# A change to a kernel

A Trainium2 kernel in raw Bass. Each change is traced through the code before it is run; then its result is given, and at the end why.

## The inputs

From the reference program:

~~~python
D_MODEL = 1024
BATCH = 1
SEQ = 128
DEPTH = 2
DEC_BATCH = 1
DEC_SEQ = 256
PAST_LEN = 128
GRID_W = 64
N_A_LAYERS = (DEPTH + 1) // 2
N_C_LAYERS = DEPTH // 2
MIX_W = D_MODEL
A_W = MIX_W // 2
HD_A = 64
H_A = A_W // HD_A
W_LORA = 64
A_LORA = 64
G_LORA = 128
A_COLS = 3 * A_W + 2 * W_LORA + 2 * A_LORA + G_LORA
B_W = MIX_W - A_W
H_B = 4
GD_B = B_W // H_B
CHUNK = 128
AB_COLS = A_COLS + 2 * B_W
CONV_W = 31
CONV_HALF = CONV_W // 2
N_KEYS = 128
N_EXPERTS = N_KEYS * N_KEYS
PEER_HEADS = 8
PEER_TOPK = 16
D_QUERY = 256
D_HALF = D_QUERY // 2
PEER_BLOCK = 128
EPS = 1e-6
LN_EPS = 1e-5
GN_EPS = 64e-5
kernel_name = 'hybrid_rwkv7_gmlp_conformer_peer_dit_step'
~~~

The reference program's inputs, by name, type and shape:

~~~text
x_prompt: float32 [1, 128, 1024]
x_sample: float32 [1, 256, 1024]
state_rwkv: float32 [1, 1, 2, 8, 64, 64]
c: float32 [1, 1024]
c_ctx: float32 [1024]
w_mod: float32 [2, 1024, 6144]
b_mod: float32 [2, 6144]
norm1: float32 [2, 1024]
norm2: float32 [2, 1024]
norm_f: float32 [1024]
w_in_ab: float32 [1, 1024, 2944]
mu_a: float32 [1, 1920]
w0: float32 [1, 2, 512]
w2: float32 [1, 2, 64, 512]
a0: float32 [1, 2, 512]
a2: float32 [1, 2, 64, 512]
g2: float32 [1, 128, 512]
k_k: float32 [1, 512]
k_a: float32 [1, 512]
r_k: float32 [1, 512]
lnx_g: float32 [1, 512]
lnx_b: float32 [1, 512]
lnv_g: float32 [1, 512]
lnv_b: float32 [1, 512]
w_s: float32 [1, 4, 128, 128]
b_s: float32 [1, 4, 128]
w_out_ab: float32 [1, 1024, 1024]
w_pw1: float32 [1, 1024, 2048]
b_pw1: float32 [1, 2048]
conv_k: float32 [1, 31, 1024]
conv_b: float32 [1, 1024]
lnc_g: float32 [1, 1024]
lnc_b: float32 [1, 1024]
w_pw2: float32 [1, 1024, 1024]
b_pw2: float32 [1, 1024]
w_query: float32 [2, 1024, 2048]
sub_keys: float32 [2, 2, 128, 128]
expert_u: float32 [2, 16384, 1024]
expert_v: float32 [2, 16384, 1024]
~~~

## The kernel

This version passes the check below. Parts that the changes do not touch are left out, as marked.

~~~python
from contextlib import ExitStack
import numpy as np
import concourse.bass as bass
from concourse import mybir
P = 128
D = 1024
DC = D // P
T_CTX, T_LAT = 128, 256
T = T_CTX + T_LAT
GROUPS = ((0, T_CTX), (T_CTX, T))
A_W = 512
HEAD = 64
# ... lines 13 to 17 left out
TS = T + 1
# ... lines 19 to 25 left out
TAP_STEP, TAP_ROUND = 4, 4
# ... lines 27 to 40 left out
BF16 = mybir.dt.bfloat16
F16 = mybir.dt.float16
# ... lines 43 to 48 stand in the diff
    ("ident", 128), ("mean_d", 128), ("iota", 128), ("zeros", 128), ("b_mod", 96), ("norm1", 16), ("norm2", 16),
    ("norm_f", 8), ("b_pw1", 16), ("conv_k", 8 * CONV_W), ("conv_b", 8), ("lnc_g", 8), ("lnc_b", 8), ("b_pw2", 8),
    ("sk", 2 * 2 * P), ("cvec", 16), ("sel", 4),
# ... lines 52 to 58 stand in the diff
]
def offsets(entries):
# ... lines 61 to 65 left out
SM, NSMALL = offsets(SMALL)
MX, NMIXER = offsets(MIXER)
# ... lines 68 to 91 left out
class Steps:
    def __init__(self, eng, sem):
        self.eng, self.sem, self.n = eng, sem, 0
    def mark(self, ins):
        self.n += 1
        ins.then_inc(self.sem, 1)
    def settle(self):
        self.eng.wait_ge(self.sem, self.n)
    def link(self, ins):
        self.mark(ins)
        self.settle()
# ... lines 103 to 146 left out
def build_trunk(nc, x_t, small_d, mixer_d, w_tiles, e_u, e_v, y_t, s_new):
    ctx = ExitStack()
    with ctx:
        def sb(name, cols, dt=F32):
            return ctx.enter_context(nc.sbuf_tensor(name, [P, cols], dt))
        def sem(name):
            return ctx.enter_context(nc.semaphore(name))
        x_sb = sb("x_sb", DC * T)
        x3 = x_sb[:, :].rearrange("p (c t) -> p c t", t=T)
# ... lines 156 to 158 left out
        scale = sb("scale", 2 * 2 * 16)
        epsb = sb("epsb", 4)
        iota_h = sb("iota_h", P, F16)
        IN_AT = 20032
        MROW = D
        ARENA = 44096 - NMIXER - DC * T - 4
        with ExitStack() as mixers:
            h_sb = mixers.enter_context(nc.sbuf_tensor("h_sb", [P, DC * T + 4], F32))
            smallm = mixers.enter_context(nc.sbuf_tensor("smallm", [P, NMIXER], F32))
            arena = mixers.enter_context(nc.sbuf_tensor("arena", [P, ARENA], F32))
        with ExitStack() as parts:
            parts.enter_context(nc.sbuf_tensor("before_parts", [P, DC * T + 4 + NMIXER + IN_AT], F32))
            in_split = parts.enter_context(nc.sbuf_tensor("in_split", [P, IN_SPLIT * 2 * D], F32R))
            in_h = parts.enter_context(nc.sbuf_tensor("in_h", [P, 2 * DC * T], F32R))
        assert IN_AT + IN_SPLIT * 2 * D + 2 * DC * T <= ARENA - MROW
        in_hp = in_h[:, :].rearrange("p (x c t) -> p x c t", x=2, t=T)
        h3 = h_sb[:, 0:DC * T].rearrange("p (c t) -> p c t", t=T)
        split = sb("split", SPLIT * 2 * D, F32R)
# ... lines 177 to 184 left out
        hot_g = sb("hot_g", GRP * 2 * JQ, F16)
# ... lines 186 to 192 stand in the diff
            return buf[:, o + a:o + (n if b is None else b)]
# ... lines 194 to 197 left out
        scale5 = scale[:, :].rearrange("p (l n c g) -> p l n c g", l=2, n=2, g=2)
# ... lines 199 to 206 left out
        row_ready = sem("mod_rows_evacuated")
# ... lines 208 to 221 left out
        pool_init = sem("pool_init")
# ... lines 223 to 226 left out
        mod_added = sem("mod_bias_added")
# ... lines 228 to 233 stand in the diff
        zs_ready = sem("z_shifted")
        act_ready = sem("act_inputs_ready")
# ... lines 236 to 241 stand in the diff
        ex_ready = sem("exps_ready")
# ... lines 243 to 246 left out
        lt_ready = sem("lt_ready")
# ... lines 248 to 253 stand in the diff
        gm_ev = sem("gmlp_mixed_evac")
        mix_ready = sem("mixer_input_ready")
        bonus_read = sem("bonus_read")
        conv_act = sem("conv_activated")
# ... lines 258 to 263 stand in the diff
        prod_ready = sem("conv_products_ready")
# ... lines 265 to 284 left out
        sq3 = ar(0, 3072).rearrange("p (c t) -> p c t", t=T)
        root = ar(3072, T)
        rstd = ar(3072 + T, T)
        o = 0
        zs = ar(o, A_CH * TS).rearrange("p (c t) -> p c t", t=TS); o += A_CH * TS
        ZP = o
        zp = ar(o, A_CH * (TS + 2)).rearrange("p (c t) -> p c t", t=TS + 2)
        GM = ZP + A_CH * (TS + 2)
        gu = ar(GM, 4 * T).rearrange("p (c t) -> p c t", t=T)
        gv = ar(GM + 1536, 4 * T).rearrange("p (c t) -> p c t", t=T)
        gc = ar(GM + 3072, 4 * T).rearrange("p (c t) -> p c t", t=T)
        gs = ar(GM + 4608, 4 * T).rearrange("p (c t) -> p c t", t=T)
# ... lines 297 to 314 left out
        tmp1, tmp2, tmp3 = (c4(ar(lt_o + i * 1540, 1540)) for i in range(3))
        ysum = c4(take(1540))
        nkk = c4(take(1540))
# ... lines 318 to 327 left out
        CO = DC * NROW * ROWP
        acc = ar(CO, DC * T).rearrange("p (c t) -> p c t", t=T)
        acq = ar(CO + 3072, DC * T).rearrange("p (c t) -> p c t", t=T)
        accs = ar(CO + 6144, DC * T).rearrange("p (c t) -> p c t", t=T)
        lroot = ar(CO + 9216 + T, T)
        lrstd = ar(CO + 9216 + 2 * T, T)
# ... lines 334 to 361 left out
        both = take(4096)
# ... lines 363 to 382 left out
        def mod_bank(k):
# ... lines 384 to 389 stand in the diff
            return a[:, m, :].rearrange("p (r t) -> p r t", t=ROW)
        block = ctx.enter_context(nc.Block())
        @block.sync
        def _(sp):
            def put(n, src, free, count):
# ... lines 395 to 397 left out
                sp.dma_start(ring[:, sl * D:(sl + 1) * D], src).then_inc(w_land[sl], 16)
# ... lines 399 to 426 left out
            for c in (0, 4):
                sp.dma_start(x3[:, c:c + 4], xd[:, c:c + 4]).then_inc(s_x, 16)
# ... lines 429 to 436 left out
            for d in range(2):
                sp.dma_start(s_new[d].rearrange("q p i -> p q i"), sm("s0", d * 256, (d + 1) * 256)
                             .rearrange("p (q i) -> p q i", i=HEAD)).then_inc(s_out, 16)
# ... lines 440 to 448 left out
        def _(pool):
# ... lines 450 to 458 stand in the diff
                    r, p_ = (n0 + k) % RING, (e0 + k) % SPLIT
                    pool.wait_ge(hi_ready, val(i, 4, e0 + k + 1))
                    pool.tensor_tensor(split[:, (2 * p_ + 1) * D:(2 * p_ + 2) * D], ring[:, r * D:(r + 1) * D],
                                       split[:, 2 * p_ * D:(2 * p_ + 1) * D].bitcast(F32), ALU.subtract)\
# ... lines 463 to 473 left out
            for m in range(IN_CH):
                if m == 1:
                    for c in range(DC):
                        pool.wait_ge(in_h_hi, c + 1)
                        pool.tensor_tensor(in_hp[:, 1, c], h3[:, c], in_hp[:, 0, c].bitcast(F32), ALU.subtract)\
                            .then_inc(in_h_lo, 1)
                r, o = (POS["in"] + m) % RING * D, m % IN_SPLIT * 2 * D
                pool.wait_ge(in_hi, m + 1)
                pool.tensor_tensor(in_split[:, o + D:o + 2 * D], ring[:, r:r + D], in_split[:, o:o + D].bitcast(F32),
# ... lines 483 to 485 left out
            pool.memset(zc[:, :, :, :], 0.0).then_inc(pool_init, 1)
            for m in range(DC):
# ... lines 488 to 496 left out
                pool.tensor_tensor(acq[:, m, :], pr[:, 0], pr[:, 2], ALU.add).then_inc(pool_tap, 1)
            rests(1)
        @block.scalar
        def _(act):
            st = Steps(act, a_step)
            norm_n = [0]
# ... lines 503 to 508 left out
            def round_tile(l, e, it=None):
# ... lines 510 to 514 left out
                act.activation(split[:, 2 * p_ * D:(2 * p_ + 1) * D], ring[:, r * D:(r + 1) * D], ACT.Copy)\
                   .then_inc(hi_ready, 1)
            def in_round(m):
                n = POS["in"] + m
                act.wait_ge(w_land[n % RING], 16 * (n // RING + 1))
                o = m % IN_SPLIT * 2 * D
                act.activation(in_split[:, o:o + D], ring[:, n % RING * D:(n % RING + 1) * D], ACT.Copy)\
                   .then_inc(in_hi, 1)
            def norm_act(l, which, ready=None, count=None):
                u = norm_n[0]
                norm_n[0] += 1
                sq3, h3, root = norm_bufs(which)[:3]
                for c in range(DC):
                    if ready is not None:
# ... lines 529 to 535 stand in the diff
                if which < 2:
                    act.wait_ge(mod_ready, 2 * l + which + 1)
                    if (l, which) == (0, 0):
                        for m in range(IN_SPLIT):
                            in_round(m)
                    if which == 1 and l == 0:
                        act.wait_ge(s_out, 32)
                    if which == 1:
                        for e in range(EARLY):
                            round_tile(l, e)
                    for c in range(DC):
                        act.wait_ge(xn_ready, DC * u + c + 1)
                        a, b = GROUPS[1]
                        act.activation(h3[:, c, a:b], sq3[:, c, a:b], ACT.Identity,
                                       scale=scale5[:, l, which, c, 1:2],
                                       bias=mod4[:, l, 24 * which + c, 1:2]).then_inc(h_ready, 1)
                        if (l, which) == (0, 0):
                            act.wait_ge(h_ready, c + 1)
                            act.activation(in_hp[:, 0, c], h3[:, c], ACT.Copy).then_inc(in_h_hi, 1)
                        if which == 1:
                            act.wait_ge(h_ready, DC * (2 * l + 1) + c + 1)
                            act.activation(hp4[:, 0, c], ph[:, c], ACT.Copy).then_inc(hi_h, 1)
# ... lines 558 to 564 stand in the diff
                act.wait_ge(dense_used, dense(POS["in"] + m))
# ... lines 566 to 568 left out
                if m < A_CH:
                    st.mark(act.activation(zp[:, m, 1:1 + T_CTX], ps[:, 0:T_CTX], ACT.Copy))
                    act.activation(zp[:, m, 1 + LAT0:1 + TS], ps[:, T_CTX:T], ACT.Copy).then_inc(z_evac, 1)
                else:
                    dst = gu[:, m - 15, :] if m < 19 else gv[:, m - 19, :]
                    act.activation(dst, ps[:, 0:T], ACT.Copy).then_inc(z_evac, 1)
# ... lines 575 to 583 stand in the diff
            mod_evac(2)
# ... lines 585 to 587 left out
            act.activation(sg, zs[:, 14, :], ACT.Sigmoid).then_inc(act_ready, 1)
# ... lines 589 to 602 stand in the diff
                                   bias=sm("w0", 4 * d + p, 4 * d + p + 1)).then_inc(lw_ev, 1)
                    act.wait_ge(lw_mm, 8 * d + 2 * p + 2)
                    act.activation(tmp2[:, p, :], half_bank(p)[:, 0:TS], ACT.Sigmoid,
# ... lines 606 to 615 stand in the diff
                    if j in MOD_EVAC and dd == d:
# ... lines 617 to 642 left out
            act.wait_ge(st_in, 5)
            act.activation(gq, gy, ACT.Square).then_inc(act_ready, 1)
            for p in range(4):
                act.wait_ge(st_mm, 12 + p + 1)
                act.activation(gmean[:, p, :], bank[4 + p][:, 0:TS], ACT.Sqrt, bias=epsb[:, 2:3]).then_inc(st_rt, 1)
# ... lines 648 to 722 left out
            for m in range(8):
                act.wait_ge(dense_used, dense(POS["pw1"] + 2 * m + 1))
                act.activation(glug[:, m % 2, :], bank[2 * (m % 2) + 1][:, 0:T], ACT.Sigmoid,
                               bias=sm("b_pw1", 8 + m, 9 + m)).then_inc(glu_g, 1)
# ... lines 727 to 733 left out
                with act.Fori(0, POOL_TAPS // TAP_STEP) as it:
                    for t in range(TAP_STEP):
                        w = DVE_TAPS + t
                        act.activation(prod[:, m % 2, bass.ds(it * TAP_STEP + t, 1), :].rearrange(
                                           "p o (r t) -> p (o r) t", t=ROW),
                                       zc[:, m, :, bass.ds(it * TAP_STEP + w, ROW)], ACT.Copy,
                                       scale=small[:, bass.ds(it * (DC * TAP_STEP) + (SM["conv_k"][0] + DC * w + m),
                                                              1)]).then_inc(prod_ready, 1)
            mod_evac(10)
            for c in range(DC):
# ... lines 744 to 750 stand in the diff
                               bias=sm("lnc_b", c, c + 1)).then_inc(conv_act, 1)
            mod_evac(11)
            for m in range(8):
# ... lines 754 to 756 left out
                act.activation(pw2t[:, m % 2, :], bank[m % 4][:, 0:T], ACT.Identity,
                               bias=sm("b_pw2", m, m + 1)).then_inc(pw2_ev, 1)
# ... lines 759 to 762 left out
        def _(pe):
            norm_n = [0]
            def landed(n):
                pe.wait_ge(w_land[n % RING], 16 * (n // RING + 1))
            def wt(n, c):
                o = (n % RING) * D + c * P
                return ring[:, o:o + P]
            def norm_pe(which=0):
                sq3 = norm_bufs(which)[0]
                u = norm_n[0]
# ... lines 773 to 780 stand in the diff
                    if ready is not None:
# ... lines 782 to 784 left out
            hs = [h3[:, c, :] for c in range(DC)]
# ... lines 786 to 788 left out
            def mod_step(k, q):
                if q == 0:
# ... lines 791 to 794 left out
                    pe.matmul(mod_bank(k)[:, :], nil[:, 0:P], nil.unsqueeze(1).to_broadcast([P, 2, 2 * P]),
# ... lines 796 to 798 left out
                for c in (2 * q, 2 * q + 1):
                    n = POS["mod%d" % k] + c
                    for hf in range(2):
                        o = (n % RING) * D + hf * 512
                        g = 32 * (hf + 2 * (c % 2))
                        mm = pe.matmul(mod_bank(k)[g:g + 2, :], sil3[:, c, :], ring[:, o:o + 512],
                                       start=False, stop=True, skip_group_check=True)
# ... lines 806 to 818 left out
                mm.then_inc(row_mm, 1)
# ... lines 820 to 825 stand in the diff
                if m >= 4:
                    pe.wait_ge(z_evac, m - 3)
                pe.wait_ge(in_lo, m + 1)
                for c in range(DC):
                    if m == 0:
                        pe.wait_ge(in_h_lo, c + 1)
                    for x, y in PARTS:
                        o = (m % IN_SPLIT * 2 + x) * D + c * P
# ... lines 834 to 838 left out
            for g in range(4):
# ... lines 840 to 852 stand in the diff
                if g < 3:
# ... lines 854 to 860 stand in the diff
                    mm = pe.matmul(half_bank(g)[:, b * P:(b + 1) * P], gtok[:, g * T + b * P:g * T + (b + 1) * P],
                                   sm("w_sT", g * P, (g + 1) * P), start=False, stop=True, skip_group_check=True)
# ... lines 863 to 868 left out
                mod_step(3, q)
# ... lines 870 to 888 stand in the diff
                        if d == 0:
# ... lines 890 to 892 left out
                    pe.matmul(half_bank(p)[:, 0:TS], sm("a2", p * P, (p + 1) * P)[q], zs[q, 13, :], start=True,
# ... lines 894 to 905 left out
                eye = sm("eye64")
                for j, (dd, name, g, e) in enumerate(RW_JOBS):
# ... lines 908 to 922 left out
                    if name in ("X", "U", "S", "Y"):
                        s = g
                        for ci, (chain, c) in enumerate(SCAN[d][s]):
                            which = 0 if chain == "lat" else 1
                            g3, w0 = c // 2, (c % 2) * 4
# ... lines 928 to 1003 left out
            for p in range(4):
                pe.matmul(bank[p][:, 0:TS], sm("head_mean"), ysum[:, p, :], start=True, stop=True).then_inc(st_mm, 1)
            pe.wait_ge(act_ready, 8)
            for p in range(4):
                pe.matmul(bank[4 + p][:, 0:TS], sm("head_mean"), gq[:, p, :], start=True, stop=True)\
                  .then_inc(st_mm, 1)
# ... lines 1010 to 1016 stand in the diff
            pe.wait_ge(bonus_read, 4)
# ... lines 1018 to 1028 left out
                mm.then_inc(dense_used, 1)
            ys = [ya3[:, c * T:(c + 1) * T] for c in range(4)] + [yb[:, c, :] for c in range(4)]
# ... lines 1031 to 1036 stand in the diff
                def part(e, x, a, b):
                    o = (2 * ((E0 + e) % SPLIT) + x) * D
# ... lines 1039 to 1078 left out
                for first, uq, vq, gq_ in PHASES:
# ... lines 1080 to 1109 left out
                    def values(e, sl):
                        for b in range(3):
                            for hf in range(2):
                                for x, y in PARTS:
                                    mm = pe.matmul(bank[2 * b + hf][:, :], cp4[:, sl, x, b * P:(b + 1) * P],
                                                   part(e, y, hf * 512, (hf + 1) * 512), start=False, stop=True,
                                                   skip_group_check=True)
# ... lines 1117 to 1141 left out
                for c in range(DC):
# ... lines 1143 to 1145 left out
                        mm = pe.transpose(bank[6 + c % 2][:, b * P:(b + 1) * P], otok[:, b, c * P:(c + 1) * P],
                                          sm("ident"))
# ... lines 1148 to 1153 stand in the diff
            pe.wait_ge(out_used, 16)
# ... lines 1155 to 1165 left out
                mm = mean(c)
# ... lines 1167 to 1174 stand in the diff
            mod_turn(11)
            for m in range(8):
                if m >= 4:
# ... lines 1178 to 1186 stand in the diff
            norm_n = [0]
            dve.sem_inc(mult_done, 2)
            dve.wait_ge(s_small, 16)
# ... lines 1190 to 1205 stand in the diff
                a, b = GROUPS[0]
# ... lines 1207 to 1213 stand in the diff
                                          mod4[:, l, 24 * which + c - 1, 0:1], ALU.mult, ALU.add)\
                           .then_inc(xn_ready, 1)
            def mod_add(k):
                dve.wait_ge(row_mm, k + 1)
                o = MOD_COL
                dve.tensor_tensor(modv[:, 16 * k:16 * k + 16].rearrange("p (c g) -> p c g", g=2),
                                  bank[7][:, o:o + 16].rearrange("p (c g) -> p c g", g=2),
                                  sm("b_mod", 8 * k, 8 * k + 8).unsqueeze(2).to_broadcast([P, 8, 2]), ALU.add)\
# ... lines 1222 to 1224 left out
                if k % 3 == 1:
                    dve.scalar_tensor_tensor(
# ... lines 1227 to 1232 stand in the diff
            dve.wait_ge(pool_init, 3)
            dve.wait_ge(s_mixer, 32)
            for m in range(A_CH):
                dve.wait_ge(z_evac, m + 1)
                t = zshift[:, m % 2, :]
                z = zp[:, m, 1:1 + TS]
                st.link(dve.tensor_tensor(t, zp[:, m, 0:TS], zp[:, m, 2:2 + TS], ALU.add))
                st.link(dve.scalar_tensor_tensor(t, t, 0.5, z, ALU.mult, ALU.subtract))
                dve.scalar_tensor_tensor(zs[:, m, :], t, sm("mu", m, m + 1), z, ALU.mult, ALU.add)\
                   .then_inc(zs_ready, 1)
# ... lines 1243 to 1252 stand in the diff
                if g == 2:
                    mod_add(2)
                dve.wait_ge(gm_mm, g + 1)
                dve.tensor_tensor(yb[:, g, :], gu[:, g, :], half_bank(g)[:, 0:T], ALU.mult).then_inc(gm_ev, 1)
            dve.wait_ge(zs_ready, A_CH)
            for p in range(4):
# ... lines 1259 to 1268 stand in the diff
                step = 1 if d == 0 else -1
                for p in range(4):
# ... lines 1271 to 1277 stand in the diff
                st.mark(dve.scalar_tensor_tensor(bt_, nkk, -1.0, tmp2, ALU.mult, ALU.mult))
                st.settle()
                for p in range(4):
                    st.mark(dve.tensor_scalar(tmp2[:, p, :], tmp2[:, p, :], -1.0, sm("k_a", p, p + 1),
                                              ALU.add, ALU.mult))
                st.settle()
                st.link(dve.scalar_tensor_tensor(tmp2, tmp2, 1.0, zs[:, 4:8, :], ALU.add, ALU.mult))
                if d == 0:
                    st.link(dve.tensor_copy(kdsum, tmp2))
                else:
                    st.link(dve.tensor_tensor(kdsum, kdsum, tmp2, ALU.add))
                st4 = state.rearrange("p (w s x) -> p w s x", w=2, s=2)
                st.mark(dve.tensor_copy(st4[:, 0, 0, :], sm("s0", d * 256, d * 256 + 256)))
                st.mark(dve.memset(st4[:, 1, 0, :], 0.0))
# ... lines 1292 to 1294 left out
                st.mark(dve.tensor_copy(pC3[:, 0:2, :], rt_[:, :, off:T_CTX:CHUNK].rearrange("p q c -> p c q")))
                st.mark(dve.tensor_copy(pC3[:, 2:6, :], rt_[:, :, LAT0 + off:TS:CHUNK].rearrange("p q c -> p c q")))
                st.mark(dve.tensor_tensor(bt_, bt_, kt_, ALU.mult))
                st.settle()
                dve.tensor_tensor(rt_, rt_, zs[:, 0:4, :], ALU.mult)
                dve.tensor_tensor(kt_, kt_, tmp2, ALU.mult)
                dve.tensor_tensor(at_, at_, nkk, ALU.mult).then_inc(sc_ready, 1)
                mod_add((5, 8)[d])
                strict = sm("strict", 64 * d, 64 * d + 64).unsqueeze(1).to_broadcast([P, 8, 64])
                incl = sm("incl", 64 * d, 64 * d + 64).unsqueeze(1).to_broadcast([P, 8, 64])
# ... lines 1305 to 1308 left out
                for j, (dd, name, g, e) in enumerate(RW_JOBS):
# ... lines 1310 to 1339 left out
                    elif name == "S":
                        s = g
                        n = len(SCAN[d][s])
                        for ci, (chain, c) in enumerate(SCAN[d][s]):
                            which = 0 if chain == "lat" else 1
# ... lines 1345 to 1350 left out
                            ins = dve.tensor_tensor(
# ... lines 1352 to 1356 left out
                    else:
                        s = g
                        n = len(SCAN[d][s])
                        for ci, (chain, c) in enumerate(SCAN[d][s]):
# ... lines 1361 to 1365 left out
                            else:
                                ins = dve.tensor_tensor(y, y, yp, ALU.add)
                            if ci < n - 1:
                                st.mark(ins)
# ... lines 1370 to 1374 left out
            st.link(dve.tensor_tensor(tmp0, kdsum, zs[:, 0:4, :], ALU.mult))
# ... lines 1376 to 1378 left out
            for p in range(4):
                dve.wait_ge(st_mm, 8 + p + 1)
                ins = dve.tensor_tensor(gy[:, p, :], ysum[:, p, :], bank[p][:, 0:TS], ALU.subtract)
            ins.then_inc(st_in, 1)
            dve.wait_ge(st_in, 5)
            for p in range(4):
# ... lines 1385 to 1391 stand in the diff
                                          ALU.mult, ALU.add))
                st.link(dve.tensor_tensor(gy[:, p, :], gy[:, p, :], rt_[:, p, :], ALU.add))
                dve.wait_ge(kk_ss, 8 + p + 1)
                for t0, c0, n in SEG:
                    ins = dve.tensor_tensor(ya3[:, p * T + t0:p * T + t0 + n], gy[:, p, c0:c0 + n],
                                            bank[4 + p][:, c0:c0 + n], ALU.mult)
                    if t0 == 0:
                        st.mark(ins)
                ins.then_inc(mix_ready, 1)
            def residual(l, gate, c, src, done):
                for g, (a, b) in enumerate(GROUPS):
                    ins = dve.scalar_tensor_tensor(x3[:, c, a:b], src[:, a:b], mod4[:, l, gate + c, g:g + 1],
                                                   x3[:, c, a:b], ALU.mult, ALU.add)
# ... lines 1405 to 1412 left out
            def top16(rows, vals, idxs, tmps, free=None):
                for r, v in zip(rows, vals):
                    st.mark(dve.max(v[:, 0:8], r))
                st.settle()
                for r, v, i, t in zip(rows, vals, idxs, tmps):
                    st.mark(dve.max_index(i[:, 0:8], v[:, 0:8], r))
# ... lines 1419 to 1577 left out
                    residual(l, 40, c, bank[6 + c % 2], out_used)
# ... lines 1579 to 1585 stand in the diff
                dve.scalar_tensor_tensor(out, zc[:, m, :, bass.ds(val(i, TAP_ROUND, t), ROW)],
                                         small[:, bass.ds(val(i, DC * TAP_ROUND, SM["conv_k"][0] + DC * t + m), 1)],
                                         out, ALU.mult, ALU.add).then_inc(conv_tap, 1)
            def conv_join(m):
                dve.wait_ge(pool_tap, 4 * (m + 1))
                dve.wait_ge(conv_tap, DVE_TAPS * (m + 1))
                st.link(dve.tensor_tensor(acc[:, m, :], acc[:, m, :], accs[:, m, :], ALU.add))
                dve.tensor_tensor(acc[:, m, :], acc[:, m, :], acq[:, m, :], ALU.add).then_inc(conv_done, 1)
            for m in range(DC):
# ... lines 1595 to 1604 left out
                dve.tensor_scalar(row(accs, m), zc[:, m, :, 1:1 + ROW], sm("conv_k", DC + m, DC + m + 1), None,
# ... lines 1606 to 1612 left out
            dve.wait_ge(st_mm, 17)
# ... lines 1614 to 1623 stand in the diff
                dve.wait_ge(pw2_ev, m + 1)
# ... lines 1625 to 1630 left out
def _constants():
    c = {}
    c["ident"] = np.eye(P)
    c["mean_d"] = np.full((P, P), 1.0 / D)
    c["mean_p"] = np.full((P, P), 1.0 / P)
    blk = (np.arange(P)[:, None] // HEAD == np.arange(P)[None, :] // HEAD) * 1.0
    c["head_sum"] = blk
    c["head_mean"] = blk / HEAD
    c["iota"] = np.tile(np.arange(P), (P, 1))
    s = (np.arange(P) % CHUNK)[:, None]
    t = np.arange(CHUNK)[None, :]
    c["strict"] = np.concatenate([s < t, s > t], 1)
    c["incl"] = np.concatenate([s <= t, s >= t], 1)
# ... lines 1644 to 1648 left out
    c["bands"] = np.concatenate(bands, 1)
    c["eye64"] = (s == t)
    keep = np.ones((2, TS))
    for ch in range(NCH):
        keep[0, tcol(ch)] = 0
        keep[1, tcol(ch) + CHUNK - 1] = 0
# ... lines 1655 to 1661 stand in the diff
    return v.reshape(-1, P).T
def _tiles(w):
    n = w.shape[1] // P
    return w.reshape(DC, P, n, P).transpose(2, 1, 0, 3).reshape(n, P, D)
def kernel(**inputs):
    import concourse.bacc as _bacc
    from concourse.bass_utils import run_bass_kernel_spmd as _run
    a = {k: np.asarray(v) for k, v in inputs.items()}
    sm = _constants()
    cc = np.concatenate
# ... lines 1672 to 1674 left out
    sm["norm_f"] = _cols(a["norm_f"])
    sm["mu"] = _cols(a["mu_a"][0])
    sm["w0"] = cc([_cols(a["w0"][0, d]) for d in range(2)], 1)
    sm["a0"] = cc([_cols(a["a0"][0, d]) for d in range(2)], 1)
    for k in ("k_k", "k_a", "r_k", "lnx_g", "lnx_b", "lnv_g", "lnv_b", "b_pw1", "conv_b", "lnc_g", "lnc_b", "b_pw2"):
        sm[k] = _cols(a[k][0])
# ... lines 1681 to 1685 left out
    b_s = np.zeros((P, 4 * P), np.float32)
# ... lines 1687 to 1715 left out
~~~

## The check

Each version is built for the chip and then run in the instruction-level simulator with its race detector on. The run must end, and the outputs must be finite and agree with the reference within bounds. A version can fail by a data race, a semaphore race, a deadlock, NaN or inf, wrong values, a read of memory that it has not written, or a refusal by the build. The simulator fills memory that was never written with NaN and refuses most reads of bytes that still belong to an earlier tile. The race detector takes semaphore waits and drains, with what follows from them, as order. Queue order serves between TensorE's matmuls and transposes, except in the row-tile case below; on another engine it does not order a compute instruction's write after an earlier compute instruction's read, whatever the distance. It also counts as data races, when nothing orders them, two engines on one PSUM bank and 32-partition quadrant, reads included; two matmuls from different row tiles of one tiling mode into one bank and quadrant; and two Pool instructions in which different Q7 cores both read or both write the same 16 partitions, the cores being counted from each operand's start partition. A wait on an engine's compute instruction covers its earlier compute instructions. Most reads of SBUF or PSUM bytes last written under another tensor's name are refused, padding included.

## Change 1, to the kernel above

~~~diff
--- before.py
+++ after.py
@@ -43,6 +43,7 @@
 GATE_UP = 2.0 ** 14
 U32 = mybir.dt.uint32
 EPS, LN_EPS, GN_EPS = 1e-6, 1e-5, 64e-5
+TQ = T // 4
 DECAY = float(np.exp(-0.5))
 LOWEST = -3.4e38
 SMALL = [
@@ -52,7 +53,7 @@
 ]
 MIXER = [
     ("mean_p", 128), ("head_sum", 128), ("head_mean", 128), ("strict", 128), ("incl", 128), ("bands", 12 * 64),
-    ("eye64", 64), ("keep", 2 * TS), ("ones", 128), ("mu", 15), ("w0", 8), ("a0", 8), ("k_k", 4), ("k_a", 4),
+    ("eye64", 64), ("keep", 2 * TS), ("pick", 128), ("mu", 15), ("w0", 8), ("a0", 8), ("k_k", 4), ("k_a", 4),
     ("r_k", 4), ("lnx_g", 4), ("lnx_b", 4), ("lnv_g", 4), ("lnv_b", 4), ("w2", A_W), ("a2", A_W), ("g2", A_W),
     ("w_sT", 4 * P), ("b_s", 4 * P),
     ("s0", 2 * NP_ * HEAD),
@@ -186,7 +187,12 @@
         gate_sum = sb("gate_sum", GRP // 2 * JQ)
         QW = JQ * T
         gated = sb("gated", 2 * QW)
-        bank = [ctx.enter_context(nc.psum_tensor("bank%d" % i, [P, 512], F32)) for i in range(8)]
+        bank = [ctx.enter_context(nc.psum_tensor("bank%d" % i, [P, 512], F32))[:, :] for i in range(4)]
+        upper = ctx.enter_context(nc.psum_tensor("upper_banks", [P, 4 * 512], F32))
+        bank += [upper[:, 512 * i:512 * i + 512] for i in range(4)]
+        spread = upper[:, :].rearrange("p (g t) -> p g t", g=4)[:, :, 0:TQ]
+        def quarters(a):
+            return a.rearrange("p (g t) -> p g t", g=4)
         def sm(name, a=0, b=None):
             buf, at = (small, SM) if name in SM else (smallm, MX)
             o, n = at[name]
@@ -228,6 +234,8 @@
         sq_ready = sem("squares_ready")
         ss_ready = sem("mean_square_ready")
         rt_ready = sem("root_ready")
+        rs_ready = sem("inverse_root_ready")
+        rs_spread = sem("inverse_root_spread")
         xn_ready = sem("x_normed")
         h_ready = sem("h_ready")
         z_evac = sem("z_evacuated")
@@ -236,6 +244,9 @@
         kk_sq = sem("kk_squares")
         kk_ss = sem("kk_sums")
         kk_rt = sem("kk_roots")
+        kk_ready = sem("kk_inverse_norms_ready")
+        kk_spread = sem("kk_inverse_norms_spread")
+        kk_used = sem("kk_scaled")
         lw_mm = sem("lora_products")
         lw_ev = sem("lora_evacuated")
         lw_sum = sem("log_decay_summed")
@@ -248,6 +259,8 @@
         st_in = sem("stat_inputs")
         st_mm = sem("stat_products")
         st_rt = sem("stat_roots")
+        gm_ready = sem("gmlp_inverse_roots_ready")
+        gm_spread = sem("gmlp_inverse_roots_spread")
         gm_t = sem("gmlp_transposed")
         gm_te = sem("gmlp_transposed_evac")
         gm_mm = sem("gmlp_mixed")
@@ -258,6 +271,8 @@
         gm_norm = sem("gmlp_normed")
         out_used = sem("expert_out_added")
         res_done = sem("residual_added")
+        ln_ready = sem("conv_inverse_root_ready")
+        ln_spread = sem("conv_inverse_root_spread")
         glu_g = sem("glu_gate_ready")
         glu_done = sem("glu_done")
         conv_tap = sem("conv_taps_added")
@@ -384,6 +399,8 @@
             return bank[2 + k if k < 2 else 7 if k < 10 else 6]
         def half_bank(p):
             return bank[4 + p if p < 3 else 0]
+        def spread_bank(g):
+            return bank[4 + g if g < 3 else 3]
         def norm_bufs(which):
             return ((sq3, h3, root, rstd), (psq, ph, proot, prstd), (fsq, ph, proot, prstd))[which]
         def row(a, m):
@@ -450,9 +467,10 @@
             pool.memset(zp[:, :, 0:1], 0.0).then_inc(pool_init, 1)
             pool.memset(zp[:, :, T_CTX + 1:T_CTX + 2], 0.0).then_inc(pool_init, 1)
             pool.memset(zp[:, :, TS + 1:TS + 2], 0.0).then_inc(pool_init, 1)
-            pool.memset(epsb[:, 0:1], EPS).then_inc(pool_init, 1)
-            pool.memset(epsb[:, 1:2], LN_EPS).then_inc(pool_init, 1)
+            pool.memset(epsb[:, 0:1], EPS * (32.0 / D) ** 2).then_inc(pool_init, 1)
+            pool.memset(epsb[:, 1:2], LN_EPS / 16).then_inc(pool_init, 1)
             pool.memset(epsb[:, 2:3], GN_EPS).then_inc(pool_init, 1)
+            pool.memset(epsb[:, 3:4], LN_EPS * (32.0 / D) ** 2).then_inc(pool_init, 1)
             def rests(l):
                 n0, e0 = POS["peer%d" % l], SEQ_TILES * l
                 def rest(k, i=0):
@@ -529,7 +547,8 @@
                         act.wait_ge(ready, count(c))
                     act.activation(sq3[:, c, :], x3[:, c, :], ACT.Square).then_inc(sq_ready, 1)
                 act.wait_ge(ss_ready, u + 1)
-                act.activation(root, bank[0][:, 0:T], ACT.Sqrt, bias=epsb[:, 0:1]).then_inc(rt_ready, 1)
+                act.activation(root[:, 0:TQ], bank[0][:, 0:TQ], ACT.Sqrt, bias=epsb[:, 0:1], scale=(32.0 / D) ** 2)\
+                   .then_inc(rt_ready, 1)
                 if (l, which) == (0, 0):
                     mod_evac(0)
                     mod_evac(1)
@@ -558,7 +577,7 @@
             act.sem_inc(gelu_done, 2)
             act.wait_ge(s_small, 16)
             act.activation(silc, silc, ACT.Silu).then_inc(silc_ready, 1)
-            act.wait_ge(pool_init, 6)
+            act.wait_ge(pool_init, 7)
             act.wait_ge(s_x, 32)
             norm_act(0, 0)
             for m in range(IN_CH):
@@ -575,9 +594,8 @@
             for g in range(4):
                 act.wait_ge(st_in, g + 1)
                 act.activation(gs[:, g, :], gc[:, g, :], ACT.Square).then_inc(act_ready, 1)
-            for g in range(4):
-                act.wait_ge(st_mm, 4 + g + 1)
-                act.activation(gs[:, g, :], half_bank(g)[:, 0:T], ACT.Sqrt, bias=epsb[:, 1:2]).then_inc(st_rt, 1)
+            act.wait_ge(st_mm, 8)
+            act.activation(gs[:, 0, :], bank[4][:, 0:T], ACT.Sqrt, bias=epsb[:, 1:2], scale=1.0 / 16).then_inc(st_rt, 1)
             for g in range(4):
                 act.wait_ge(gm_t, g + 1)
                 act.activation(gtok[:, g * T:(g + 1) * T], bank[g][:, 0:T], ACT.Copy).then_inc(gm_te, 1)
@@ -589,14 +607,13 @@
             act.wait_ge(kk_sq, 1)
             act.activation(tmp2, nkk, ACT.Square).then_inc(act_ready, 1)
             mod_evac(3)
-            for p in range(4):
-                act.wait_ge(kk_ss, p + 1)
-                act.activation(tmp1[:, p, :], bank[p][:, 0:TS], ACT.Sqrt).then_inc(kk_rt, 1)
+            act.wait_ge(kk_ss, 4)
+            act.activation(tmp1[:, 0, :], bank[4][:, 0:TS], ACT.Sqrt).then_inc(kk_rt, 1)
             for d in range(2):
                 if d == 1:
                     act.wait_ge(rw_mm, RW_AT[(0, "Y", 3)] + 1)
                 else:
-                    act.wait_ge(lw_sum, 1)
+                    act.wait_ge(kk_spread, 4)
                 for p in range(4):
                     act.wait_ge(lw_mm, 8 * d + 2 * p + 1)
                     act.activation(tmp1[:, p, :], bank[p][:, 0:TS], ACT.Sigmoid,
@@ -606,10 +623,10 @@
                                    bias=sm("a0", 4 * d + p, 4 * d + p + 1)).then_inc(lw_ev, 1)
                 if d == 0:
                     mod_evac(4)
-                act.wait_ge(lw_sum, 2 * d + 2)
+                act.wait_ge(lw_sum, 2 * d + 1)
                 act.activation(rt_, tmp3, ACT.Exp, scale=-DECAY).then_inc(ex_ready, 1)
                 act.activation(kt_, tmp3, ACT.Exp, scale=DECAY).then_inc(ex_ready, 1)
-                act.wait_ge(lw_sum, 2 * d + 3)
+                act.wait_ge(lw_sum, 2 * d + 2)
                 act.activation(at_, tmp1, ACT.Exp, scale=-DECAY).then_inc(ex_ready, 1)
                 mod_evac((5, 8)[d])
                 for j, (dd, name, g, e) in enumerate(RW_JOBS):
@@ -744,7 +761,8 @@
                 act.wait_ge(st_in, 6 + c)
                 act.activation(acq[:, c, :], accs[:, c, :], ACT.Square).then_inc(act_ready, 1)
             act.wait_ge(st_mm, 18)
-            act.activation(lroot, bank[5][:, 0:T], ACT.Sqrt, bias=epsb[:, 1:2]).then_inc(st_rt, 1)
+            act.activation(lroot[:, 0:TQ], bank[5][:, 0:TQ], ACT.Sqrt, bias=epsb[:, 3:4], scale=(32.0 / D) ** 2)\
+               .then_inc(st_rt, 1)
             for c in range(DC):
                 act.wait_ge(st_in, 14 + c)
                 act.activation(h3[:, c, :], accs[:, c, :], ACT.Silu, scale=sm("lnc_g", c, c + 1),
@@ -773,8 +791,19 @@
                 norm_n[0] += 1
                 for c in range(DC):
                     pe.wait_ge(sq_ready, DC * u + c + 1)
-                    mm = pe.matmul(bank[0][:, 0:T], sm("mean_d"), sq3[:, c, :], start=(c == 0), stop=(c == DC - 1))
+                    for g in range(4):
+                        mm = pe.matmul(bank[0][32 * g:32 * g + 32, 0:TQ], sm("mean_d", 0, 32),
+                                       sq3[:, c, TQ * g:TQ * g + TQ], start=(c == 0), stop=(c == DC - 1),
+                                       skip_group_check=True)
                 mm.then_inc(ss_ready, 1)
+            def norm_spread(which=0):
+                rstd = norm_bufs(which)[3]
+                u = norm_n[0]
+                pe.wait_ge(rs_ready, u)
+                for g in range(4):
+                    mm = pe.matmul(bank[4 + g][:, 0:TQ], sm("mean_d")[32 * g:32 * g + 32],
+                                   rstd[32 * g:32 * g + 32, 0:TQ], start=True, stop=True)
+                mm.then_inc(rs_spread, 1)
             def linear(n, out, rhs, ready=None, before=0):
                 landed(n)
                 for c in range(DC):
@@ -820,6 +849,7 @@
             norm_pe()
             mod_rows(0)
             mod_rows(1)
+            norm_spread()
             mod_turn(0)
             mod_turn(1)
             for m in range(IN_CH):
@@ -840,13 +870,16 @@
                 pe.matmul(bank[g][:, 0:T], sm("mean_p"), gv[:, g, :], start=True, stop=True).then_inc(st_mm, 1)
             for g in range(4):
                 pe.wait_ge(act_ready, g + 1)
-                pe.matmul(half_bank(g)[:, 0:T], sm("mean_p"), gs[:, g, :], start=True, stop=True).then_inc(st_mm, 1)
+                pe.matmul(bank[4][32 * g:32 * g + 32, 0:T], sm("mean_p", 0, 32), gs[:, g, :], start=True, stop=True,
+                          skip_group_check=True).then_inc(st_mm, 1)
             pe.wait_ge(st_in, 4)
             mod_step(2, 0)
+            pe.wait_ge(gm_ready, 1)
+            for g in range(4):
+                pe.matmul(spread_bank(g)[:, 0:T], sm("mean_p")[32 * g:32 * g + 32], gs[32 * g:32 * g + 32, 0, :],
+                          start=True, stop=True).then_inc(gm_spread, 1)
             for g in range(4):
                 pe.wait_ge(gm_norm, g + 1)
-                if g == 0:
-                    pe.wait_ge(st_rt, 4)
                 for b in range(3):
                     mm = pe.transpose(bank[g][:, b * P:(b + 1) * P], gc[:, g, b * P:(b + 1) * P], sm("ident"))
                 mm.then_inc(gm_t, 1)
@@ -854,7 +887,7 @@
                     mod_step(2, g + 1)
             for g in range(4):
                 pe.wait_ge(gm_te, g + 1)
-                pe.matmul(half_bank(g)[:, 0:T].rearrange("p (b t) -> p b t", t=P), sm("ones")[0:1],
+                pe.matmul(half_bank(g)[:, 0:T].rearrange("p (b t) -> p b t", t=P), sm("keep", 1, 2)[0:1].to_broadcast([1, P]),
                           sm("b_s", g * P, (g + 1) * P)[0:1].unsqueeze(1).to_broadcast([1, 3, P]), start=True,
                           stop=False, skip_group_check=True)
                 for b in range(3):
@@ -870,19 +903,24 @@
             pe.wait_ge(act_ready, 7)
             pe.wait_ge(gm_ev, 4)
             for p in range(4):
-                pe.matmul(bank[p][:, 0:TS], sm("head_sum"), tmp2[:, p, :], start=True, stop=True).then_inc(kk_ss, 1)
+                pe.matmul(bank[4][32 * p:32 * p + 32, 0:TS], sm("head_sum", 48, 80), tmp2[:, p, :], start=True,
+                          stop=True, skip_group_check=True).then_inc(kk_ss, 1)
             mod_turn(3)
+            pe.wait_ge(kk_ready, 1)
+            for p in range(4):
+                pe.matmul(bank[p][:, 0:TS], sm("pick")[32 * p:32 * p + 32], tmp1[32 * p:32 * p + 32, 0, :], start=True,
+                          stop=True).then_inc(kk_spread, 1)
             def H(hp):
                 return slice(hp * 64, hp * 64 + 64)
             for d in range(2):
                 q = slice(d * 64, d * 64 + 64)
-                if d == 0:
-                    pe.wait_ge(kk_rt, 4)
-                else:
+                if d == 1:
                     pe.wait_ge(rw_evA, RW_EV[RW_AT[(0, "U", 3)]][1])
                     pe.wait_ge(rw_evV, RW_EV[RW_AT[(0, "Y", 3)]][1])
                     mod_turn(7)
                 for p in range(4):
+                    if d == 0:
+                        pe.wait_ge(kk_used, p + 1)
                     pe.matmul(bank[p][:, 0:TS], sm("w2", p * P, (p + 1) * P)[q], th[q], start=True, stop=True)\
                       .then_inc(lw_mm, 1)
                     if p == 3:
@@ -1010,7 +1048,7 @@
             pe.wait_ge(sc_ready, 3)
             for p in range(4):
                 pe.matmul(bank[p][:, 0:TS], sm("head_sum"), tmp0[:, p, :], start=True, stop=True).then_inc(kk_ss, 1)
-            pe.wait_ge(st_rt, 8)
+            pe.wait_ge(st_rt, 5)
             for p in range(4):
                 pe.matmul(bank[4 + p][:, 0:TS], sm("g2", p * P, (p + 1) * P), sg, start=True, stop=True)\
                   .then_inc(kk_ss, 1)
@@ -1031,6 +1069,7 @@
             for m in range(RING, 8):
                 linear(POS["out"] + m, bank[m][:, 0:T], ys)
             norm_pe(1)
+            norm_spread(1)
             pe.wait_ge(res_done, 8)
             def peer_pe(l):
                 E0, U0, V0, M0 = SEQ_TILES * l, NK * l, NK * l, NK * l
@@ -1148,6 +1187,7 @@
                     mm.then_inc(out_t, 1)
             peer_pe(0)
             norm_pe()
+            norm_spread()
             def mean(c):
                 pe.wait_ge(conv_done, c + 1)
                 return pe.matmul(bank[4][:, 0:T], sm("mean_d"), acc[:, c, :], start=(c == 0), stop=(c == DC - 1))
@@ -1167,8 +1207,16 @@
             mm.then_inc(st_mm, 1)
             for c in range(DC):
                 pe.wait_ge(act_ready, 9 + c)
-                mm = pe.matmul(bank[5][:, 0:T], sm("mean_d"), acq[:, c, :], start=(c == 0), stop=(c == DC - 1))
+                for g in range(4):
+                    mm = pe.matmul(bank[5][32 * g:32 * g + 32, 0:TQ], sm("mean_d", 0, 32),
+                                   acq[:, c, TQ * g:TQ * g + TQ], start=(c == 0), stop=(c == DC - 1),
+                                   skip_group_check=True)
             mm.then_inc(st_mm, 1)
+            pe.wait_ge(ln_ready, 1)
+            for g in range(4):
+                mm = pe.matmul(bank[4 + g][:, 0:TQ], sm("mean_d")[32 * g:32 * g + 32],
+                               lrstd[32 * g:32 * g + 32, 0:TQ], start=True, stop=True)
+            mm.then_inc(ln_spread, 1)
             mod_turn(10)
             mod_rows(11)
             pe.wait_ge(conv_act, 8)
@@ -1178,9 +1226,11 @@
                     pe.wait_ge(pw2_ev, m - 3)
                 linear(POS["pw2"] + m, bank[m % 4][:, 0:T], hs)
             norm_pe(1)
+            norm_spread(1)
             pe.wait_ge(res_done, 16)
             peer_pe(1)
             norm_pe(2)
+            norm_spread(2)
         @block.vector
         def _(dve):
             st = Steps(dve, v_step)
@@ -1190,16 +1240,20 @@
             st.mark(dve.tensor_copy(iota_h[:, :], sm("iota")))
             def bc(ap, shape):
                 return ap.to_broadcast(shape)
+            def norm_inverse(which):
+                root, rstd = norm_bufs(which)[2:]
+                norm_n[0] += 1
+                dve.wait_ge(rt_ready, norm_n[0])
+                dve.reciprocal(rstd[:, 0:TQ], root[:, 0:TQ]).then_inc(rs_ready, 1)
             def norm_dve(l, which):
-                sq3, h3, root, rstd = norm_bufs(which)
+                sq3, h3 = norm_bufs(which)[:2]
                 final = which == 2
-                u = norm_n[0]
-                norm_n[0] += 1
-                dve.wait_ge(rt_ready, u + 1)
-                st.link(dve.reciprocal(rstd, root))
+                if (l, which) != (0, 0):
+                    norm_inverse(which)
+                dve.wait_ge(rs_spread, norm_n[0])
                 if final:
                     for c in range(DC):
-                        dve.scalar_tensor_tensor(h3[:, c, :], x3[:, c, :], sm("norm_f", c, c + 1), rstd,
+                        dve.scalar_tensor_tensor(quarters(h3[:, c, :]), quarters(x3[:, c, :]), sm("norm_f", c, c + 1), spread,
                                                  ALU.mult, ALU.mult).then_inc(y_ready, 1)
                     return
                 dve.wait_ge(mod_ready, 2 * l + which + 1)
@@ -1207,7 +1261,7 @@
                 first = st.n
                 for c in range(DC + 1):
                     if c < DC:
-                        st.mark(dve.tensor_tensor(sq3[:, c, :], x3[:, c, :], rstd, ALU.mult))
+                        st.mark(dve.tensor_tensor(quarters(sq3[:, c, :]), quarters(x3[:, c, :]), spread, ALU.mult))
                     if c >= 1:
                         dve.wait_ge(v_step, first + c)
                         dve.tensor_scalar(h3[:, c - 1, a:b], sq3[:, c - 1, a:b], scale5[:, l, which, c - 1, 0:1],
@@ -1227,6 +1281,7 @@
                         scale5[:, l, n], mod4[:, l, 24 * n + 8:24 * n + 16], 1.0,
                         sm("norm%d" % (n + 1), 8 * l, 8 * l + 8).unsqueeze(2).to_broadcast([P, 8, 2]),
                         ALU.add, ALU.mult).then_inc(mod_ready, 1)
+            norm_inverse(0)
             mod_add(0)
             mod_add(1)
             norm_dve(0, 0)
@@ -1243,10 +1298,11 @@
             for g in range(4):
                 dve.wait_ge(st_mm, g + 1)
                 dve.tensor_tensor(gc[:, g, :], gv[:, g, :], bank[g][:, 0:T], ALU.subtract).then_inc(st_in, 1)
+            dve.wait_ge(st_rt, 1)
+            dve.reciprocal(gs[:, 0, :], gs[:, 0, :]).then_inc(gm_ready, 1)
             for g in range(4):
-                dve.wait_ge(st_rt, g + 1)
-                st.link(dve.reciprocal(gs[:, g, :], gs[:, g, :]))
-                st.link(dve.tensor_tensor(gc[:, g, :], gc[:, g, :], gs[:, g, :], ALU.mult))
+                dve.wait_ge(gm_spread, g + 1)
+                st.link(dve.tensor_tensor(gc[:, g, :], gc[:, g, :], spread_bank(g)[:, 0:T], ALU.mult))
                 dve.tensor_scalar(gc[:, g, :], gc[:, g, :], sm("lnv_g", g, g + 1), sm("lnv_b", g, g + 1),
                                   ALU.mult, ALU.add).then_inc(gm_norm, 1)
             for g in range(4):
@@ -1259,10 +1315,13 @@
                 ins = dve.tensor_scalar(nkk[:, p, :], zs[:, 4 + p, :], sm("k_k", p, p + 1), None, ALU.mult)
             ins.then_inc(kk_sq, 1)
             mod_add(3)
-            dve.wait_ge(kk_rt, 4)
-            st.link(dve.tensor_scalar(tmp1, tmp1, 1e-12, None, ALU.max))
-            st.link(dve.reciprocal(tmp1, tmp1))
-            dve.scalar_tensor_tensor(nkk, nkk, -1.0, tmp1, ALU.mult, ALU.mult).then_inc(lw_sum, 1)
+            dve.wait_ge(kk_rt, 1)
+            st.link(dve.tensor_scalar(tmp1[:, 0, :], tmp1[:, 0, :], 1e-12, None, ALU.max))
+            dve.reciprocal(tmp1[:, 0, :], tmp1[:, 0, :]).then_inc(kk_ready, 1)
+            for p in range(4):
+                dve.wait_ge(kk_spread, p + 1)
+                dve.scalar_tensor_tensor(nkk[:, p, :], nkk[:, p, :], -1.0, bank[p][:, 0:TS], ALU.mult, ALU.mult)\
+                   .then_inc(kk_used, 1)
             dve.memset(ysum[:, :, T_CTX:LAT0], 0.0)
             for d in range(2):
                 dve.wait_ge(lw_ev, 8 * d + 8)
@@ -1271,7 +1330,7 @@
                     ins = dve.tensor_tensor_scan(tmp3[:, p, ::step], sm("keep", d * TS, (d + 1) * TS)[:, ::step],
                                                  tmp1[:, p, ::step], 0.0, ALU.mult, ALU.add)
                 ins.then_inc(lw_sum, 1)
-                dve.wait_ge(lw_sum, 2 * d + 2)
+                dve.wait_ge(lw_sum, 2 * d + 1)
                 dve.tensor_tensor(tmp1, tmp3, tmp1, ALU.subtract).then_inc(lw_sum, 1)
                 if d == 0:
                     mod_add(4)
@@ -1385,7 +1444,7 @@
                 dve.wait_ge(kk_ss, 4 + p + 1)
                 dve.tensor_tensor(rt_[:, p, :], zs[:, 8 + p, :], bank[p][:, 0:TS], ALU.mult).then_inc(bonus_read, 1)
             for p in range(4):
-                dve.wait_ge(st_rt, 4 + p + 1)
+                dve.wait_ge(st_rt, p + 2)
                 st.link(dve.reciprocal(gmean[:, p, :], gmean[:, p, :]))
                 st.link(dve.tensor_tensor(gy[:, p, :], gy[:, p, :], gmean[:, p, :], ALU.mult))
                 st.link(dve.tensor_scalar(gy[:, p, :], gy[:, p, :], sm("lnx_g", p, p + 1), sm("lnx_b", p, p + 1),
@@ -1579,7 +1638,7 @@
             peer_dve(0)
             dve.wait_ge(out_used, 16)
             norm_dve(1, 0)
-            dve.wait_ge(pool_init, 7)
+            dve.wait_ge(pool_init, 8)
             def conv(m, i, t):
                 out = row((acc, accs)[t % 2], m)
                 dve.wait_ge(conv_tap, val(i, TAP_ROUND, m * DVE_TAPS + t - 1))
@@ -1614,10 +1673,11 @@
             for c in range(DC):
                 dve.tensor_tensor(accs[:, c, :], acc[:, c, :], bank[4][:, 0:T], ALU.subtract).then_inc(st_in, 1)
             dve.wait_ge(st_in, 13)
-            dve.wait_ge(st_rt, 9)
-            st.link(dve.reciprocal(lrstd, lroot))
+            dve.wait_ge(st_rt, 6)
+            dve.reciprocal(lrstd[:, 0:TQ], lroot[:, 0:TQ]).then_inc(ln_ready, 1)
+            dve.wait_ge(ln_spread, 1)
             for c in range(DC):
-                dve.tensor_tensor(accs[:, c, :], accs[:, c, :], lrstd, ALU.mult).then_inc(st_in, 1)
+                dve.tensor_tensor(quarters(accs[:, c, :]), quarters(accs[:, c, :]), spread, ALU.mult).then_inc(st_in, 1)
             mod_add(10)
             mod_add(11)
             for m in range(8):
@@ -1655,7 +1715,8 @@
     keep[:, T_CTX] = 0
     c["keep"] = np.tile(keep.reshape(1, -1), (P, 1))
     c["zeros"] = np.zeros((P, P))
-    c["ones"] = np.ones((P, P))
+    r = np.arange(P)
+    c["pick"] = (r[:, None] // 16 % 2 == r[None, :] // HEAD) / 16.0
     c["sel"] = (np.arange(P)[:, None] % 64 == np.array([0, 1, 32, 33])[None, :])
     return {k: np.asarray(v, np.float32) for k, v in c.items()}
 def _cols(v):
~~~

### Trace

1. Hunks in order.
 - TQ = 96. "ones" becomes "pick" in MIXER (128 columns each).
 - Banks 0-3 stay separate tensors. Banks 4-7 become views of `upper`, and `spread` covers columns 0:96 of all four.
 - New semaphores: rs_ready, rs_spread, kk_ready, kk_spread, kk_used, gm_ready, gm_spread, ln_ready, ln_spread.
 - `spread_bank` gives banks 4, 5, 6, 3.
 - epsb is scaled and gains column 3, so pool_init gains one.
 - ACT: Sqrt runs on 96 columns in norm and conv LN, and once each for gMLP and kk. st_rt, kk_rt and lw_sum are recounted.
 - PE: the sums go to 32-partition quadrants of bank 0, 4 or 5, then spread matmuls go to banks 4-7, `spread_bank`, or banks 0-3.
 - DVE: reciprocals on the packed form; multiplies read PSUM.
 - `pick` is built on the host.

2. Arithmetic of the norm. In quadrant g every partition holds the mean square of tokens 96g..96g+95. Sqrt with scale (32/1024)^2 and bias EPS·(32/1024)^2 gives sqrt(ms+EPS)/32, and the reciprocal gives 32/sqrt. The spread sums 32 rows of 1/1024 times that: 32·32/1024 = 1. Conv LN uses epsb[:, 3:4] with the same factors. gMLP: scale 1/16 gives a quarter root, its reciprocal is 4x, and 32·4/128 = 1. The values agree.

3. kk. `sm("head_sum", 48, 80)` selects 16 columns of head 0 and 16 of head 1, so quadrant p holds both head sums. `pick` takes rows with r//16%2 equal to the output head, 16 rows at 1/16, total 1. The 1e-12 clamp still precedes the reciprocal. Values close.

4. Does a `start=True` in one quadrant destroy another quadrant's sum? The Trainium skill's PSUM page puts the cleared region at the bank times the quadrants written, so c = 0 clears only its own quadrant g. The spread matmuls come from four row tiles of one tiling mode, which must not share a bank and quadrant when nothing orders them. Norm and LN use banks 4, 5, 6, 7; gMLP uses 4, 5, 6, 3; kk uses 0, 1, 2, 3. All are distinct.

5. Operands. The DVE reads only one PSUM tensor in `tensor_tensor(quarters(..), quarters(..), spread, ..)`, and a read across banks is allowed on trn2. `sm("keep", 1, 2)[0:1]` is a step-0 stationary operand in F32. keep[0, 1] is 1 if column 1 is no chunk start; pC3 takes two steps of CHUNK below T_CTX = 128, so starts are 64 apart. The bias row survives.

6. Counters.
 - pool_init: three zp memsets plus four epsb make 7, zc makes 8. ACT waits 7 and DVE waits 8.
 - st_rt: 1 for gMLP, 4 for group norm (2..5), 1 for LN (6). DVE waits p+2 and 6, PE waits 5.
 - lw_sum: d=0 gives 1 and 2, d=1 gives 3 and 4. ACT waits 2d+1 and 2d+2, DVE waits 2d+1.
 - kk_ss keeps 4+4+4.
 These are consistent.

7. gMLP banks. PE writes bank 4 quadrants, ACT reads it after st_mm 8, DVE inverts, and the spread overwrites bank 4 after gm_ready, hence after ACT. Bank 3 was last read by the DVE subtraction, and `pe.wait_ge(st_in, 4)` covers it. The transpose into bank 3 (g = 3) waits gm_norm 4. Half_bank 0 into bank 4 waits gm_te 1, which follows gm_norm 1. Closed.

8. kk banks. Bank 4 is taken after gm_ev 4. The spread to banks 0-3 follows kk_ready. The w2 matmul into bank p waits `kk_used, p + 1`. The a2 matmul into bank 0 at p = 3 follows. ACT rewrites tmp1 after kk_spread 4, so PE has read it. The nkk writes reach the later DVE readers through kk_used, PE and lw_ev. Closed.

9. First norm. After the spread PE runs `mod_turn(0)` and `mod_turn(1)`. mod_add reads bank 7 at MOD_COL for every k, so these turns write bank 7. Can they collide with DVE reading `spread`, which includes bank 7? DVE runs `mod_add(0)` and `mod_add(1)` first, and each does `dve.wait_ge(row_mm, k + 1)`. Both turns are complete before the first spread read. MOD_COL's value is left out. The in-projection evacuates with a four-deep rhythm; its bank line is left out.

10. Norms before the peer blocks. Every residual has been read, since the squares wait for x3, so writing banks 4-7 is safe. After `pe.wait_ge(res_done, 8)` peer_pe begins while DVE may still be reading spread for later c. Which banks its first matmuls take is in left-out lines, so this stays open. The norm before the conv is followed by pw1, whose gate reads use `bank[2 * (m % 2) + 1]`, in the lower banks; no conflict shows there.

11. Conv layer norm. PE order is: `pe.wait_ge(ln_ready, 1)`, four matmuls into banks 4, 5, 6, 7, `mm.then_inc(ln_spread, 1)`, then at once `mod_turn(10)` and `mod_rows(11)`. DVE order is: `dve.wait_ge(ln_spread, 1)`, eight `tensor_tensor(quarters(accs..), .., spread, ..)`, and only then `mod_add(10)` and `mod_add(11)`.
 Writing first: bank 6 holds mod 10's rows (`7 if k < 10 else 6`). ACT's `mod_evac(10)` precedes the LN Sqrt, so st_rt 6 and ln_ready cover it. That part closes.

12. What orders the PE work after the spread against the eight DVE reads? mod_turn(10) must write bank 7, since mod_add(10) reads `bank[7][:, o:o + 16]` after row_mm 11. mod_rows(11) writes `mod_bank(11)` = bank 6, all 512 columns. Spread reads touch bank 6 and bank 7 in all quadrants for c = 0..7. The turn's natural input, mod_evac(10), finished before ln_ready. The next printed PE wait, `pe.wait_ge(conv_act, 8)`, would follow the DVE reads through st_in, but it stands after mod_rows(11).

13. Could a left-out wait in mod_turn or mod_step save this? Their bodies are partly left out and unchanged. A wait on mod_added 10 would refer to mod_add(9), long before; one on mod_added 11 would deadlock mod_turn(10), because mod_add(10) waits for it. Before the change, DVE read a `lrstd` in SBUF here, so no wait on those reads was needed. The first norm put the mod_adds ahead of the spread reads; here they follow.

14. Consequence. PE writes banks 7 and 6 while DVE may read them, in the same quadrants. Different columns do not help, since the skill's PSUM page says that a different address in the same bank and quadrant still collides. In bank 6, columns 0:96 are also overwritten outright by mod 11 (zeroed by the `nil` matmul), which would damage tokens 192..287.

15. Weighing. Arithmetic, counters, gMLP and kk close. The peer entry is undecided. The LN spread against mod_turn(10) and mod_rows(11) is unordered by every printed line, and the race detector counts it whatever the timing. The forecast is a PSUM bank race between TensorE and VectorE at the conv layer norm.

Verdict before the run: it fails with a data race (chance of passing: 7 in 100).

### Result

The version failed with a data race.

~~~text
PsumBankConflict: PSUM bank conflict (core 0): DVE READ(upper_banks) and the earlier PE WRITE(upper_banks) both use PSUM bank 6, partitions 0-31, and nothing orders them: the earlier instruction is PE instruction #12235 and engine DVE is only synchronized with PE instructions through #12226.
Prior Instruction I-11449 :  PE Matmult wait:S[mod_rows_evacuated]>=11 out=[dt.float32@upper_banks_set+1024:[[2048, 128], [1, 512]]] in=[dt.bfloat16@small_set+768:[[2952, 128], [0, 2], [1, 256]], dt.bfloat16@small_set+768:[[2952, 128], [1, 128]]] start_tensor_calc=True stop_tensor_calc=True tile_size=(128, 128) tile_position=(0, 0) 
Current Instruction I-16836 : DVE TensorTensor wait:S[conv_inverse_root_spread]>=1 out=[dt.float32@arena_set+10656:[[35519, 128], [1, 384]]] in=[dt.float32@arena_set+10656:[[35519, 128], [1, 384]], dt.float32@upper_banks_set:[[2048, 128], [512, 4], [1, 96]]] op=AluOpType.mult  update:S[stat_inputs]++1
~~~

## Trying a fix

Step 12 found it: PE #12235, the prior instruction, is the zeroing matmul of `mod_rows(11)` into bank 6 (`upper_banks` offset 1024). The current DVE multiply by `spread`, waiting only for `conv_inverse_root_spread`, knows PE through #12226. Before `mod_turn(10)`, PE needs the eighth multiply's count, 4 + 1 + 8 + 8 = 21.

~~~diff
--- before.py
+++ after.py
@@ -1218,4 +1218,5 @@
                                lrstd[32 * g:32 * g + 32, 0:TQ], start=True, stop=True)
             mm.then_inc(ln_spread, 1)
+            pe.wait_ge(st_in, 21)
             mod_turn(10)
             mod_rows(11)
~~~

All eight multiplies now finish before PE touches bank 7 in `mod_turn(10)` or bank 6 in `mod_rows(11)`. They wait for `ln_spread`, already given, and `mod_add(10)` comes after them, so no cycle shows. ACT's matching `st_in, 14 + c` supports 21. The remaining risk is behind this point: `peer_pe(1)`, the final norm and the numerical bounds. The first peer entry raised no report, which favours the second. Chance of passing: 86 in 100.

The patched version passed the check.

The run confirms that with the wait on st_in nothing is reported and the values agree; the patched version was not run on a chip. The patch cures the fault: 21 counts the eighth multiply. That I-11449 belongs to `mod_rows(11)` is likely, its body being left out. PE gives up overlapping `mod_turn(10)` and `mod_rows(11)` with the multiplies. A wait placed only before `mod_rows(11)` would leave the likely bank 7 write of `mod_turn(10)` unordered.

## Why change 1 failed

The rule that decides is the check's: two engines on one PSUM bank and 32-partition quadrant race unless something orders them, reads included. Before the change the multiplies read `lrstd` in SBUF, so PE had only the older contents of banks 6 and 7 to wait for.

A chip could be harmed too: the Trainium skill's PSUM page says that accesses which overlap in time raise PSUM_COLLISION and that the colliding reads mostly return wrong data.

The trace in hindsight. The forecast before the run was right. Steps 11 to 13 decided it.

Steps 9, 12 and 13 rested on the left-out bodies of mod_turn and mod_step. The message settles the doubt for bank 6: it says that nothing orders the write it names against the read. The bank 7 write of mod_turn(10) stays likely, no run having named it; in the patched version the wait stands ahead of it as well. Step 10's open peer entry is settled for the simulator: the patched version keeps that norm spread in banks 4-7 and passes.

To carry over. When a statistic moves from SBUF into PSUM, list every access that another engine makes to those banks and quadrants after writing the statistic, and find for each what orders it against the reads; a wait that shows only that older contents were evacuated does not serve.
